# A change to a kernel

A Trainium2 kernel in Tile. Each change is traced through the code before it is run; then its result is given, and at the end why.

## The inputs

From the reference program:

~~~python
D_MODEL = 1024
BATCH = 1
SEQ = 256
DEPTH = 2
CHUNK = 64
Q_BLOCK = 128
NORM_EPS = 1e-6
NEG_INF = -1e30
N_EVEN = (DEPTH + 1) // 2
N_ODD = DEPTH // 2
RWKV_HEAD_DIM = 64
RWKV_WIDTH = D_MODEL // 2
RWKV_HEADS = RWKV_WIDTH // RWKV_HEAD_DIM
DECAY_LORA = 64
ICLR_LORA = 64
GATE_LORA = 160
RWKV_GN_EPS = 1e-5 * RWKV_HEAD_DIM
RWKV_SPLITS = (RWKV_WIDTH, 2 * RWKV_WIDTH, 3 * RWKV_WIDTH,
               3 * RWKV_WIDTH + DECAY_LORA, 3 * RWKV_WIDTH + DECAY_LORA + ICLR_LORA)
RWKV_COLS = 3 * RWKV_WIDTH + DECAY_LORA + ICLR_LORA + GATE_LORA
S5_WIDTH = D_MODEL - RWKV_WIDTH
S5_GROUP = 16
S5_GROUPS = S5_WIDTH // S5_GROUP
S5_STATE = 64
S5_DT_MIN = 1e-3
S5_DT_MAX = 1e-1
IN_COLS = RWKV_COLS + S5_WIDTH
MIX_WIDTH = RWKV_WIDTH + S5_WIDTH
DIFF_HEAD_DIM = 64
DIFF_V_DIM = 2 * DIFF_HEAD_DIM
DIFF_HEADS = D_MODEL // DIFF_V_DIM
DIFF_WIDTH = DIFF_HEADS * DIFF_V_DIM
MEM_LEN = 256
MEM_HEADS = 4
MEM_HEAD_DIM = D_MODEL // MEM_HEADS
D_FF = 2816
N_EXPERTS = 8
TOP_K = 2
~~~

The reference program's inputs, by name, type and shape:

~~~text
x: float32 [1, 256, 1024]
mem: float32 [1, 256, 1024]
norm_mix: float32 [2, 1024]
norm_xattn: float32 [2, 1024]
norm_mem: float32 [2, 1024]
norm_ffn: float32 [2, 1024]
xa_w_q: float32 [2, 1024, 1024]
xa_w_kv: float32 [2, 1024, 2048]
xa_q_gain: float32 [2, 256]
xa_k_gain: float32 [2, 256]
xa_w_o: float32 [2, 1024, 1024]
hy_w_in: float32 [1, 1024, 2336]
rw_mu: float32 [1, 1824]
rw_w0: float32 [1, 512]
rw_w_up: float32 [1, 64, 512]
rw_a0: float32 [1, 512]
rw_a_up: float32 [1, 64, 512]
rw_g_up: float32 [1, 160, 512]
rw_k_k: float32 [1, 512]
rw_k_a: float32 [1, 512]
rw_r_k: float32 [1, 8, 64]
rw_ln_w: float32 [1, 512]
rw_ln_b: float32 [1, 512]
s5_lam_re: float32 [1, 32, 64]
s5_lam_im: float32 [1, 32, 64]
s5_log_dt: float32 [1, 32]
s5_b_re: float32 [1, 32, 64, 16]
s5_b_im: float32 [1, 32, 64, 16]
s5_c_re: float32 [1, 32, 16, 64]
s5_c_im: float32 [1, 32, 16, 64]
s5_d: float32 [1, 512]
s5_w_glu: float32 [1, 512, 512]
s5_b_glu: float32 [1, 512]
hy_w_out: float32 [1, 1024, 1024]
ff_w_gate: float32 [1, 1024, 2816]
ff_w_up: float32 [1, 1024, 2816]
ff_w_down: float32 [1, 2816, 1024]
da_w_qkv: float32 [1, 1024, 3072]
da_q_gain: float32 [1, 64]
da_k_gain: float32 [1, 64]
da_lam_q1: float32 [1, 64]
da_lam_k1: float32 [1, 64]
da_lam_q2: float32 [1, 64]
da_lam_k2: float32 [1, 64]
da_sub_gain: float32 [1, 128]
da_w_o: float32 [1, 1024, 1024]
moe_w_router: float32 [1, 1024, 8]
moe_b_router: float32 [1, 8]
moe_w_gate: float32 [1, 8, 1024, 3584]
moe_w_up: float32 [1, 8, 1024, 3584]
moe_w_down: float32 [1, 8, 3584, 1024]
~~~

## The kernel

This version passes the check below. Parts that the changes do not touch are left out, as marked.

~~~python
import math
from contextlib import ExitStack
import concourse.bass as bass
import concourse.tile as tile
from concourse import mybir
from concourse._compat import with_exitstack
F32 = mybir.dt.float32
F32R = mybir.dt.float32r
I32 = mybir.dt.int32
AF = mybir.ActivationFunctionType
ALU = mybir.AluOpType
AX = mybir.AxisListType
PSUM = bass.MemoryType.PSUM
D = 1024
T = 256
# ... lines 16 to 33 left out
                  ("gm0", 8), ("gm1", 8), ("dgq", 1), ("dgk", 1), ("dsub", 1)):
    COLS[_name] = (_at, _at + _n)
    _at += _n
NCOLS = _at
def _layout(spec):
    d, at = {}, 0
    for name, n in spec:
        d[name] = (at, at + n)
        at += n
# ... lines 43 to 49 stand in the diff
    dbg = dbg or {}
    def pool(name, bufs, **kw):
        return ctx.enter_context(tc.tile_pool(name=name, bufs=bufs, **kw))
    const = pool("const", 1)
    sm = pool("sm", 3)
    W = {}
    def scoped(cx, name, bufs, **kw):
        return cx.enter_context(tc.tile_pool(name=name, bufs=bufs, reuse_waits="tile", **kw))
    def weight_pools(cx, raw, split, per=4):
        W["per"] = per
        W["raw"] = scoped(cx, "rawp", raw)
        W["spl"] = scoped(cx, "wp", split)
    ps_fl = pool("ps_fl", 2, space=PSUM)
    cst = const.tile([128, NCONST], F32, name="cst")
    cols = const.tile([128, NCOLS], F32, name="cols")
# ... lines 65 to 67 left out
    def col(name, i=0):
        lo, hi = COLS[name]
        return cols[:, lo + i:lo + i + 1]
# ... lines 71 to 73 left out
    def bcast_row(ap_row, n):
        return bass.AP(tensor=ap_row.tensor, offset=ap_row.offset, ap=[[0, 128], [1, n]])
    def chunks(src, nk=8, cw=512):
        per = W["per"]
        for r in range(0, nk, per):
            raw = W["raw"].tile([128, per * cw], F32, name="raw", tag="raw")
            nc.sync.dma_start(raw, src[:, r * cw:(r + per) * cw])
            for g in range(0, per, 2):
                wh = W["spl"].tile([128, 2 * cw], F32R, name="wh", tag="wh")
                wl = W["spl"].tile([128, 2 * cw], F32R, name="wl", tag="wl")
                rv = raw[:, g * cw:(g + 2) * cw]
                nc.scalar.activation(wh, rv, AF.Copy)
                nc.vector.tensor_tensor(wl, rv, wh, op=ALU.subtract)
                for j in range(2):
                    yield r + g + j, wh[:, j * cw:(j + 1) * cw], wl[:, j * cw:(j + 1) * cw]
    def mm3(out, lt, r, start, stop, **kw):
        nc.tensor.matmul(out, lhsT=lt[0], rhs=r[0], start=start, stop=False, **kw)
        nc.tensor.matmul(out, lhsT=lt[0], rhs=r[1], start=False, stop=False, **kw)
        nc.tensor.matmul(out, lhsT=lt[1], rhs=r[0], start=False, stop=stop, **kw)
    def mm(out, lt, r, start=True, stop=True, **kw):
        nc.tensor.matmul(out, lhsT=lt, rhs=r, start=start, stop=stop, **kw)
    def rsqrt_small(dst, src, n, scale, eps, sm=sm):
        t = sm.tile([128, n], F32, name="rsq", tag="rsq")
        nc.gpsimd.tensor_scalar(t, src, scale, eps, op0=ALU.mult, op1=ALU.add)
        nc.gpsimd.tensor_tensor(dst, t, mhalf[:, :n], op=ALU.pow)
    def norm(src, gain, jp, inplace=False):
        hn = jp.tile([128, D], F32, name="hn", tag="hn")
        ss = sm.tile([128, 1], F32, name="ss", tag="ss")
        nc.scalar.activation(hn, src, AF.Square, accum_out=ss)
        if inplace:
            hn = src
        rs = sm.tile([128, 1], F32, name="rs", tag="rs")
        rsqrt_small(rs, ss, 1, 1.0 / D, EPS)
        nc.vector.scalar_tensor_tensor(hn, src, rs, gain, op0=ALU.mult, op1=ALU.mult)
        return hn
    def transpose_split(src, dh, dl, c0, b, psp, tag, n=8):
        for g in range(0, n, 4):
            pt = psp.tile([128, 4, 128], F32, name="pt", tag=tag)
            for c in range(4):
                nc.tensor.transpose(pt[:, c], src[:, (g + c) * 128:(g + c + 1) * 128], ident)
            s = slice(c0 + g, c0 + g + 4)
            t = slice(b * 128, (b + 1) * 128)
            nc.scalar.activation(dh[:, s, t], pt, AF.Copy)
            nc.vector.tensor_tensor(dl[:, s, t], pt, dh[:, s, t], op=ALU.subtract)
# ... lines 118 to 120 left out
    def norm_T(i, srcs, xtp, jp, psp, inplace=False):
        g = jp.tile([128, D], F32, name="gain", tag="gain")
        nc.sync.dma_start(g, bcast_row(a["gains"][i:i + 1, :], D))
# ... lines 124 to 127 left out
    def tok_linear(xt, wsrc, evac, ntiles, psp, tag):
        for n in range(ntiles):
            p = [psp.tile([128, 512], F32, name="pm", tag=tag) for b in range(2)]
            for k, wh, wl in chunks(wsrc[n]):
                for b in range(2):
                    t = slice(b * 128, (b + 1) * 128)
                    mm3(p[b], (xt[0][:, k, t], xt[1][:, k, t]), (wh, wl), k == 0, k == 7)
            for b in range(2):
                evac(n, b, p[b])
    f2 = "p a b -> p (a b)"
    def bc(x, n):
        return x[:, None, :].to_broadcast([128, n, x.shape[1]])
    cright = ExitStack()
    fkp = scoped(cright, "fkp", 1, side="right")
    frw = scoped(cright, "frw", 2, side="right")
    fwp = scoped(cright, "fwp", 3, side="right")
# ... lines 144 to 155 stand in the diff
    rp = scoped(ca, "rp", 1)
    cs_ = ExitStack()
    sp = scoped(cs_, "sp", 1)
    x0 = sp.tile([128, 2, D], F32, name="x0")
    for b in range(2):
        nc.sync.dma_start(x0[:, b], a["x"][b * 128:(b + 1) * 128, :])
    nc.sync.dma_start(cst, a["consts"])
    xt = norm_T(0, [x0[:, b] for b in range(2)], rp, sp, ps_tr, True)
    nc.sync.dma_start(cols, a["cols"])
    hcst = hk.tile([128, NHCONST], F32, name="hcst")
    nc.sync.dma_start(hcst, a["hconsts"])
    def H(name):
        lo, hi = HCONST[name]
        return hcst[:, lo:hi]
    def feat_linear(src, groups, cw=512):
        for k, wh, wl in chunks(src, 8, cw):
            for p, m0, width, first in groups:
                mm3(p, (wh[:, m0:m0 + width], wl[:, m0:m0 + width]), (xt[0][:, k], xt[1][:, k]),
                    k == 0 and first, k == 7, skip_group_check=True)
    n16 = [0]
    def p16():
        n16[0] += 1
        return s5.tile([128, 16], F32, name=f"s5c{n16[0]}")
    def c16(name):
        lo, hi = COLS[name]
        return cols[:, lo:hi]
    gts, gstt, gtt = nc.gpsimd.tensor_scalar, nc.vector.scalar_tensor_tensor, nc.gpsimd.tensor_tensor
    rho, fr, fh, fl = [p16() for _ in range(4)]
    halfpi = s5.tile([128, 1], F32, name="halfpi")
    cpad = s5.tile([128, 2, 16, 32], F32, name="cpad")
    sbw = s5.tile([128, 2, 4, 128], F32, name="sbw")
    nc.sync.dma_start(sbw, a["s5_b"])
    def s5_constants():
# ... lines 189 to 206 left out
        gstt(fl, fh, -PI_A, rr, op0=ALU.mult, op1=ALU.add)
        gstt(fl, fh, -(PI_B + PI_C), fl, op0=ALU.mult, op1=ALU.add)
        gts(fl, fl, 1.0 / TWO_PI, None, op0=ALU.mult)
# ... lines 210 to 233 left out
        nc.sync.dma_start(scw, a["s5_c"])
# ... lines 235 to 238 left out
        gtt(x1, scw[:, 0], b16(cr), op=ALU.mult)
        gtt(x2, scw[:, 1], b16(ci), op=ALU.mult)
        for o in (0, 1):
            s = slice(o * 64, o * 64 + 64)
            gtt(cpad[s, 0, :, o * 16:o * 16 + 16], x1[s], x2[s], op=ALU.subtract)
        gtt(x1, scw[:, 0], b16(ci), op=ALU.mult)
        gtt(x2, scw[:, 1], b16(cr), op=ALU.mult)
        for o in (0, 1):
            s = slice(o * 64, o * 64 + 64)
# ... lines 248 to 255 stand in the diff
                wh = fwp.tile([128, 512], F32R, name="fwh", tag="fwh")
                wl = fwp.tile([128, 512], F32R, name="fwl", tag="fwl")
                rv = raw[:, j * 512:(j + 1) * 512]
                if gain is None:
                    nc.scalar.activation(wh, rv, AF.Copy)
                    nc.vector.tensor_tensor(wl, rv, wh, op=ALU.subtract)
                else:
                    g = col(gain, r + j)
                    nc.scalar.activation(wh, rv, AF.Copy, scale=g)
                    nc.vector.scalar_tensor_tensor(wl, rv, g, wh, op0=ALU.mult, op1=ALU.subtract)
                yield r + j, wh, wl
# ... lines 267 to 270 left out
    def memory_norm():
        for b in range(2):
# ... lines 273 to 283 left out
            transpose_split(mem, mth, mtl, 0, b, ps_fl, "fl")
    def memory_kv(l):
# ... lines 286 to 288 left out
        nc.gpsimd.tensor_tensor(gg, cols[:, lo:hi], cols[:, lo2:hi2], op=ALU.mult)
        for n in range(4):
            p = [ps_fl.tile([128, 512], F32, name="pf", tag="fl") for b in range(2)]
            for k, wh, wl in fchunks(a["wkv"][4 * l + n], 8, f"gm{l}"):
                for b in range(2):
                    t = slice(b * 128, (b + 1) * 128)
                    mm3(p[b], (mth[:, k, t], mtl[:, k, t]), (wh, wl), k == 0, k == 7)
            for b in range(2):
# ... lines 297 to 302 left out
                for j in range(2):
                    js = slice(j * 256, j * 256 + 256)
# ... lines 305 to 307 left out
                for j in range(2):
                    js = slice(j * 256, j * 256 + 256)
                    nc.scalar.activation(kx[:, js], p[b][:, js], AF.Copy, scale=rs[:, j:j + 1])
                pt = ps_fl.tile([128, 2, 2, 128], F32, name="ptf", tag="fl")
# ... lines 312 to 317 left out
    def low_priority(fn, by=100000):
        at = tc.cur_priority
# ... lines 320 to 326 left out
    cs_.close()
    zp = scoped(ca, "zp", 2)
    wk = scoped(ca, "wk", 5)
    low_priority(memory_work)
    wlr = rp.tile([128, 512], F32, name="wlr")
    nc.sync.dma_start(wlr[0:64], a["w_up"])
    nc.sync.dma_start(wlr[64:128], a["a_up"])
    gup = rp.tile([128, 2, 512], F32, name="gup")
    nc.sync.dma_start(gup[:, 0], a["g_up"][0:128, :])
    nc.sync.dma_start(gup[0:32, 1], a["g_up"][128:160, :])
    hcol = rk.tile([128, 12], F32, name="hcol")
    w0c = COLS["w0"][0]
    nc.vector.tensor_scalar(hcol[:, 0:8], cols[:, w0c:w0c + 8], 0.5, None, op0=ALU.mult)
    bgc = COLS["b_glu"][0]
    nc.vector.tensor_scalar(hcol[:, 8:12], cols[:, bgc:bgc + 4], 0.5, None, op0=ALU.mult)
# ... lines 342 to 344 left out
    for o in (0, 1):
        s = slice(o * 64, o * 64 + 64)
        nc.gpsimd.tensor_copy(rksel[s, :, o:o + 1], cols[s, rkc:rkc + 4, None])
    uT = s5.tile([128, 4, T], F32, name="uT")
    yb = uT
    def s5_scan():
        iota = C("iota")
        for m in range(4):
            py = ps_s5.tile([128, T], F32, name="py", tag="s5")
            for q in range(4):
                j = 4 * m + q
                rows = slice(32 * q, 32 * q + 32)
                ta = s5w.tile([128, T], F32, name="ta", tag="ta")
                tb_ = s5w.tile([128, T], F32, name="tb", tag="tb")
                sc = s5w.tile([128, 2, T], F32, name="scs", tag="scs")
# ... lines 360 to 363 left out
                gstt(ta, iota, jc(fl), tb_, op0=ALU.mult, op1=ALU.subtract)
# ... lines 365 to 368 left out
                pbu = ps_s5.tile([128, 2, T], F32, name="pbu", tag="s5")
                for ri in range(2):
                    mm(pbu[:, ri], sbw[rows, ri, m], uT[rows, m])
                xc = s5w.tile([128, 2, T], F32, name="xc", tag="xc")
                z = s5w.tile([128, 2, T], F32, name="zz", tag="zz")
# ... lines 374 to 385 left out
                for ri in range(2):
                    mm(py[rows], cpad[:, ri, j], xc[:, ri], ri == 0, ri == 1)
            nc.vector.scalar_tensor_tensor(yb[:, m], uT[:, m], col("s5_d", m), py, op0=ALU.mult, op1=ALU.add)
            t1 = s5w.tile([128, T], F32, name="t1", tag="ta")
# ... lines 390 to 394 left out
    p = [ps_mm.tile([128, 2, T], F32, name="pm", tag="mm") for _ in range(2)]
    feat_linear(a["hy"][3], [(p[m // 2][:, m % 2], m * 128, 128, m % 2 == 0) for m in range(4)])
# ... lines 397 to 399 left out
    zm = rp.tile([128, 3, T + 1], F32, name="zm")
    nc.gpsimd.memset(zm[:, :, 0:1], 0.0)
    p = [ps_mm.tile([128, 512], F32, name="pm", tag="mm") for _ in range(2)]
    feat_linear(a["hy_m"], ((p[0][:, 0:T], 0, 128, True), (p[0][:, T:], 128, 128, False),
# ... lines 404 to 406 left out
    def project(n):
        z = zp.tile([128, 4, T + 1], F32, name="z", tag="z")
        nc.gpsimd.memset(z[:, :, 0:1], 0.0)
        p = [ps_mm.tile([128, 2, T], F32, name="pm", tag="mm") for _ in range(2)]
        feat_linear(a["hy"][n], [(p[m // 2][:, m % 2], m * 128, 128, m % 2 == 0) for m in range(4)])
# ... lines 412 to 422 left out
    zr = rp.tile([128, 3, T], F32, name="zr")
    for i, (mu, width) in enumerate((("mu_wa", 128), ("mu_g0", 128), ("mu_g1", 32))):
# ... lines 425 to 428 left out
    sg = rp.tile([128, 2, T], F32, name="sg")
# ... lines 430 to 433 left out
    for b in range(2):
        tb = slice(b * 128, (b + 1) * 128)
        pg = ps_mm.tile([128, 512], F32, name="pm", tag="mm")
        mm(pg, sg[:, 0, tb], gup[:, 0], True, False)
        mm(pg, sg[0:32, 1, tb], gup[0:32, 1], False, True)
# ... lines 439 to 441 left out
    for br, dst in ((0, lw), (1, av)):
        s = slice(br * 64, br * 64 + 64)
        for m2 in range(2):
            p = ps_mm.tile([128, 2, T], F32, name="pm", tag="mm")
# ... lines 446 to 458 left out
    nc.vector.tensor_tensor_scan(cs.rearrange(f2), rst.rearrange(f2), lw.rearrange(f2), 0.0, op0=ALU.mult, op1=ALU.add)
# ... lines 460 to 473 left out
    for b in range(2):
        for p_ in range(4):
            mm(pk[:, b, 2 * p_:2 * p_ + 2], sq[:, p_, b * 128:(b + 1) * 128], H("sel2"))
    rs = rp.tile([128, 2, 8], F32, name="rs_kk")
    t = sm.tile([128, 2, 8], F32, name="t_kk", tag="t_kk")
    nc.vector.tensor_scalar(t, pk, 1e-24, None, op0=ALU.max)
    nc.gpsimd.tensor_tensor(rs, t, mhalf[:, 0:16].rearrange("p (a b) -> p a b", a=2), op=ALU.pow)
    pr = ps_tr.tile([128, 2, 128], F32, name="pr", tag="tr")
    for b in range(2):
# ... lines 483 to 489 stand in the diff
            mm(p[:, j], sel8[0:8, 2 * m2 + j], rst_)
        s = slice(2 * m2, 2 * m2 + 2)
        nc.vector.tensor_tensor(kk[:, s], kk[:, s], p, op=ALU.mult)
    bt = rk.tile([128, 4, T], F32, name="bt")
    nc.gpsimd.tensor_tensor(bt, av, en, op=ALU.mult)
    nc.vector.tensor_tensor(bt, bt, kk, op=ALU.mult)
    ka = w4("ka")
    for m in range(4):
# ... lines 498 to 515 left out
    def tokmajor(src, name):
        d = rk.tile([128, 2, 512], F32, name=name)
        for b in range(2):
            p = ps_tr.tile([128, 4, 128], F32, name="pt", tag="tr")
            for m in range(4):
                nc.tensor.transpose(p[:, m], src[:, m, b * 128:(b + 1) * 128], ident)
            nc.scalar.activation(d[:, b], p.rearrange(f2), AF.Copy)
        return d
    vtk = tokmajor(v, "vtk")
    ktk = tokmajor(kt, "ktk")
    btk = tokmajor(bt, "btk")
    ca.close()
# ... lines 528 to 544 stand in the diff
    bd32 = H("bd32").rearrange("p (a c) -> p a c", a=4)
    bd64 = H("bd64").rearrange("p (a c) -> p a c", a=2)
    hs = lambda hd: slice(hd * 64, hd * 64 + 64)
    def head_matrices(b, q, xs0, os0):
        tb = slice(b * 128, (b + 1) * 128)
        def ps(*shape):
            return ps_bm.tile([128, *shape], F32, name="pm", tag="bm")
        n2 = u4.tile([128, 4, 2, 128], F32, name="n2", tag="n2")
        arb = u4.tile([128, 4, 128], F32, name="arb", tag="arb")
        a2 = u1.tile([128, 4, 2, 128], F32, name="a2", tag="a2")
        for j in range(4):
            hd = 4 * q + j
            p_, o = hd // 2, (hd % 2) * 64
            s = slice(o, o + 64)
            p = ps(4, 128)
            mm(p[:, 0], ar[s, p_, 0, tb], bt[s, p_, tb])
            mm(p[:, 1], bt[s, p_, tb], ar[s, p_, 1, tb])
            mm(p[:, 2:4], kt[s, p_, tb], ar[s, p_, :, tb])
            nc.vector.tensor_tensor(n2[:, j], p[:, 0:1].to_broadcast([128, 2, 128]), mask_n, op=ALU.mult)
            nc.vector.tensor_tensor(arb[:, j], p[:, 1], mask_a[:, 0], op=ALU.mult)
            nc.vector.tensor_tensor(a2[:, j], p[:, 2:4], mask_a[:, 1:3], op=ALU.mult)
        for i, dst in ((0, xs0), (1, os0)):
            p = ps(256)
            for j in range(4):
                mm(p[:, hs(j)], a2[:, j, i], vtk[:, b, hs(4 * q + j)])
            nc.scalar.activation(dst[:, q * 256:(q + 1) * 256], p, AF.Copy)
        yield
        w, yd = H("eye32")[:, None, :].to_broadcast([128, 4, 32]), None
        for l in range(5):
            p = ps(4, 32)
            for j in range(4):
                mm(p[:, j], n2[:, j, 0], w[:, j])
            qq = u4.tile([128, 4, 32], F32, name="qq", tag="qq")
            nc.vector.tensor_tensor(qq, p, bc(lev[:, l], 4), op=ALU.mult)
            yield
            if l:
                p = ps(4, 32)
                for j in range(4):
                    mm(p[:, j], yd[:, j], qq[:, j])
                nc.vector.tensor_tensor(w, w, p, op=ALU.add)
# ... lines 585 to 593 stand in the diff
            yd = u4.tile([128, 4, 128], F32, name="yd", tag="yd")
            nc.scalar.activation(yd, p, AF.Copy)
            yield
        w64 = u4.tile([128, 4, 2, 32], F32, name="w64", tag="w64")
        nc.vector.tensor_tensor(w64, w[:, :, None, :].to_broadcast([128, 4, 2, 32]),
                                bd64[:, None].to_broadcast([128, 4, 2, 32]), op=ALU.mult)
# ... lines 600 to 606 stand in the diff
        for j in range(4):
            mm(p[:, j], yd[:, j], q64[:, j])
        yt = u4.tile([128, 4, 64], F32, name="yt", tag="yt")
        nc.vector.tensor_tensor(yt, w64.rearrange("p a b c -> p a (b c)"), p, op=ALU.add)
        return arb, yt
    def all_matrices():
        xo = [[u2.tile([128, 512], F32, name=n, tag=n) for n in ("xs0", "os0")] for _ in range(2)]
        gens = {(b, q): head_matrices(b, q, *xo[b]) for b in range(2) for q in range(2)}
        res = {}
        while len(res) < 4:
            for k, g in gens.items():
                if k not in res:
                    try:
                        next(g)
                    except StopIteration as e:
# ... lines 622 to 630 stand in the diff
            tcs = slice(step * 64, step * 64 + 64)
            if step:
                px = ps_bm.tile([128, 512], F32, name="pm", tag="bm")
                for p_ in range(4):
                    mm(px[rows, p_ * 128:p_ * 128 + 128], ar[:, p_, 0, tcs], states[step][:, p_])
                nc.vector.tensor_tensor(xs0[rows], xs0[rows], px[rows], op=ALU.add)
            pu = ps_bm.tile([128, 512], F32, name="pm", tag="bm")
            for hd in range(8):
                mm(pu[rows, hs(hd)], yts[hd // 4][rows, hd % 4], xs0[rows, hs(hd)])
            nc.scalar.activation(us[rows], pu[rows], AF.Copy, scale=-1.0)
            if step < 3:
                pS = ps_bm.tile([128, 4, 128], F32, name="pm", tag="bm")
                for p_ in range(4):
                    ps_ = slice(p_ * 128, p_ * 128 + 128)
                    mm(pS[:, p_], ktk[rows, b, ps_], vtk[rows, b, ps_], start=True, stop=False)
                    mm(pS[:, p_], btk[rows, b, ps_], us[rows, ps_], start=False, stop=True)
                sn, so = rs2.tile([128, 4, 128], F32, name="S", tag="S"), states[step]
                states[step + 1] = sn
                for p_ in range(4):
                    dc = ec[:, p_, step, 64:65]
# ... lines 651 to 657 stand in the diff
            step = 2 * b + c
            rows = slice(c * 64, c * 64 + 64)
            if step:
                for p_ in range(4):
                    mm(po[rows, p_ * 128:p_ * 128 + 128], ar[:, p_, 1, step * 64:step * 64 + 64], states[step][:, p_],
                       start=False, stop=True, skip_group_check=True)
        g8 = lambda x: x.rearrange("p (h v) -> p h v", h=8)
        b8 = lambda x: x[:, :, None].to_broadcast([128, 8, 64])
        oc = os0
        nc.vector.tensor_tensor(oc, oc, po, op=ALU.add)
        st = sm.tile([128, 8], F32, name="st", tag="st8")
        nc.vector.tensor_reduce(st, g8(oc), axis=AX.X, op=ALU.add)
        nc.vector.tensor_scalar(st, st, 1.0 / 64, None, op0=ALU.mult)
        nc.vector.tensor_tensor(g8(oc), g8(oc), b8(st), op=ALU.subtract)
        sqo = u1.tile([128, 512], F32, name="sqo", tag="sqo")
        nc.scalar.activation(sqo, oc, AF.Square)
        vs = sm.tile([128, 8], F32, name="vs", tag="st8")
        nc.vector.tensor_reduce(vs, g8(sqo), axis=AX.X, op=ALU.add)
        rso = sm.tile([128, 8], F32, name="rso", tag="st8")
# ... lines 677 to 692 stand in the diff
        nc.vector.scalar_tensor_tensor(gl, yb, 0.5, gh, op0=ALU.mult, op1=ALU.subtract)
        p = [ps_s5.tile([128, 2, T], F32, name="pm", tag="s5") for _ in range(2)]
        for k, wh, wl in fchunks(a["w_glu"], 4):
            for m in range(4):
                ms = slice(m * 128, m * 128 + 128)
                mm3(p[m // 2][:, m % 2], (wh[:, ms], wl[:, ms]), (gh[:, k], gl[:, k]),
                    k == 0 and m % 2 == 0, k == 3, skip_group_check=True)
        for m in range(4):
            t1 = s5w.tile([128, T], F32, name="t1", tag="ta")
# ... lines 702 to 707 left out
        nc.scalar.activation(ymix_h[:, 4:8], yb, AF.Copy)
        nc.vector.tensor_tensor(ymix_l[:, 4:8], yb, ymix_h[:, 4:8], op=ALU.subtract)
    s5_gate()
    cx.close()
    ce = ExitStack()
    hp = ctx.enter_context(tc.tile_pool(name="hp", bufs=1, reuse_waits="tile"))
    h = hp.tile([128, 2, D], F32, name="h")
    for b in range(2):
        nc.sync.dma_start(h[:, b], a["x"][b * 128:(b + 1) * 128, :])
    hb = [h[:, b] for b in range(2)]
    def add_h(n, b, p):
        s = slice(n * 512, (n + 1) * 512)
        nc.vector.tensor_tensor(h[:, b, s], h[:, b, s], p, op=ALU.add)
    ep = lambda name, bufs: scoped(ce, name, bufs)
# ... lines 722 to 729 stand in the diff
    aw = ep("aw", 2)
    def dump(name):
        if name in dbg:
            for b in range(2):
                nc.sync.dma_start(dbg[name][b * 128:(b + 1) * 128, :], h[:, b])
    def cross_attention(l):
        kT = kvp.tile([128, 2, 2, 4, 128], F32, name="kT", tag="kT")
        vm = kvp.tile([128, 2, D], F32, name="vm", tag="vm")
        for i in range(4):
            nc.sync.dma_start(kT[:, i // 2, i % 2].rearrange(f2), kdr[l][i])
# ... lines 740 to 742 left out
        def evac(n, b, p):
            qx = aw.tile([128, 512], F32, name="qx", tag="kx")
            ss = sm.tile([128, 2], F32, name="ssq", tag="ss2")
            for j in range(2):
                js = slice(j * 256, j * 256 + 256)
# ... lines 748 to 778 left out
            po = ps_tr.tile([128, 4, 128], F32, name="pt", tag="tr")
            for j in range(2):
                for e in range(2):
                    c0 = (2 * n + j) * 256 + e * 128
                    for mc in range(2):
                        mm(po[:, 2 * j + e], vm[:, mc, c0:c0 + 128], pT[:, 2 * j + mc], mc == 0, mc == 1)
            s, t = slice(4 * n, 4 * n + 4), slice(b * 128, (b + 1) * 128)
            nc.scalar.activation(ot[0][:, s, t], po, AF.Copy)
            nc.vector.tensor_tensor(ot[1][:, s, t], po, ot[0][:, s, t], op=ALU.subtract)
        tok_linear(xt, a["wq"][2 * l:2 * l + 2], evac, 2, ps_mm, "mm")
        tok_linear(ot, a["wo"][2 * l:2 * l + 2], add_h, 2, ps_mm, "mm")
    def dense_ffn():
        xt = norm_T(6, hb, xtp, jp, ps_tr)
        pd = [[ps_mm.tile([128, 512], F32, name="pm", tag="mm") for _ in range(2)] for _ in range(2)]
        def down(i, hh, hl):
            for c, wh, wl in chunks(a["wdn"][i], 4):
                kk, half = c // 2, c % 2
                for b in range(2):
                    t = slice(b * 128, (b + 1) * 128)
                    mm3(pd[b][half], (hh[:, kk, t], hl[:, kk, t]), (wh, wl), i == 0 and kk == 0, i == 10 and kk == 1)
        prev = None
        for i in range(11):
            p = [ps_tr.tile([128, 2, T], F32, name="pgu", tag="tr"), ps_tr.tile([128, 2, T], F32, name="pgu", tag="tr")]
            for k, wh, wl in chunks(a["wgu"][i]):
                for m in range(2):
                    for gu in range(2):
                        c0 = gu * 256 + m * 128
                        mm3(p[m][:, gu], (wh[:, c0:c0 + 128], wl[:, c0:c0 + 128]), (xt[0][:, k], xt[1][:, k]),
# ... lines 807 to 819 left out
        for b in range(2):
            for n in range(2):
                add_h(n, b, pd[b][n])
    def diff_attention():
# ... lines 824 to 853 left out
        def heads(n, b, p):
# ... lines 855 to 863 left out
            nk = 128 * (b + 1)
            po = ps_mm.tile([128, 4, 128], F32, name="pod", tag="mm")
            hg = 512 // nk
            for j0 in range(0, 4, hg):
                lgs, sus = [], []
                for c in range(2):
                    rows = slice(c * 64, c * 64 + 64)
                    sc = ps_tr.tile([128, hg, nk], F32, name="scd", tag="tr")
                    for j in range(hg):
                        mm(sc[:, j], qT[rows, j0 + j], kT[rows, 4 * n + j0 + j, 0:nk])
                    lg = aw.tile([128, hg, nk], F32, name="lg", tag=f"pr{c}")
                    for j in range(hg):
                        i = 2 * (j0 + j) + c
                        nc.vector.scalar_tensor_tensor(lg[:, j], sc[:, j], rs[:, i:i + 1],
                                                       ali[:, 4 * n + j0 + j, 128 * b:128 * b + nk],
# ... lines 879 to 900 left out
                for j in range(hg):
                    hd = 4 * n + j0 + j
                    for c in range(b + 1):
                        mm(po[:, j0 + j], aT[:, j, c], vd[:, c, hd * 128:(hd + 1) * 128], c == 0, c == b)
            on = aw.tile([128, 4, 128], F32, name="on", tag="kx")
            nc.scalar.activation(on, po, AF.Square)
# ... lines 907 to 910 left out
            nc.vector.tensor_tensor(on, po, r4[:, :, None].to_broadcast([128, 4, 128]), op=ALU.mult)
# ... lines 912 to 914 left out
            s, t = slice(4 * n, 4 * n + 4), slice(b * 128, (b + 1) * 128)
# ... lines 916 to 930 left out
                nc.scalar.activation(kT[:, 4 * n:4 * n + 4, b * 128:(b + 1) * 128], pt, AF.Copy, scale=gg)
        tok_linear(xt, a["wqkv"], evac, 6, ps_mm, "mm")
        tok_linear(ot, a["wdo"], add_h, 2, ps_mm, "mm")
    cross_attention(0)
    dump("h0b")
    dense_ffn()
    dump("h0c")
    cl = ExitStack()
    memp = scoped(cl, "memp", 1)
# ... lines 940 to 946 stand in the diff
    dump("h1b")
    ce.close()
    cm = ExitStack()
    mp = lambda name, bufs: scoped(cm, name, bufs)
    m1 = mp("m1", 1)
    mx2 = mp("mx2", 2)
    g = m1.tile([128, D], F32, name="gain7")
    nc.sync.dma_start(g, bcast_row(a["gains"][7:8, :], D))
    wr = m1.tile([128, 8, 8], F32, name="wr")
    nc.sync.dma_start(wr, a["w_router"])
    br = m1.tile([128, 8], F32, name="br")
    nc.sync.dma_start(br, bcast_row(a["b_router"][0:1, :], 8))
# ... lines 959 to 967 left out
    pf = m1.tile([128, 2, 8, 128], F32R, name="pf")
    gfl = m1.tile([128, 2, 8], F32, name="gfl")
    def route(b):
# ... lines 971 to 973 left out
        lp_ = ps_fl.tile([128, 8], F32, name="lgp", tag="fl")
# ... lines 975 to 1006 left out
        rp_ = ps_fl.tile([128, 8], F32, name="rkp", tag="fl")
# ... lines 1008 to 1011 left out
        for e in range(8):
            (nc.gpsimd if e > 3 else v).tensor_scalar(pf[:, b, e], iota128, rank[:, b, e:e + 1], sel[:, b, e:e + 1],
# ... lines 1014 to 1016 left out
    cp = ps_fl.tile([128, 8], F32, name="cnt", tag="fl")
# ... lines 1018 to 1026 left out
    dk = lambda name, bufs: scoped(ck, name, bufs)
# ... lines 1028 to 1031 left out
    def gather(pr):
        gh = xg.tile([128, 8, 256], F32R, name="gh", tag="gh")
        gl = xg.tile([128, 8, 256], F32R, name="gl", tag="gl")
        for k2 in range(4):
            p = ps_tr.tile([128, 2, 256], F32, name="pgt", tag="tr")
            for j in range(2):
                ks = slice((2 * k2 + j) * 128, (2 * k2 + j + 1) * 128)
                i = 0
                for src in (hnh, hnl):
                    for b in range(2):
                        mm(p[:, j], src[:, b, ks], pf[:, b, 2 * pr:2 * pr + 2].rearrange("p a c -> p (a c)"),
                           i == 0, i == 3)
                        i += 1
            s = slice(2 * k2, 2 * k2 + 2)
# ... lines 1046 to 1048 left out
    def expert(e, gx):
        es = slice((e % 2) * 128, (e % 2 + 1) * 128)
        pt = ps_tr.tile([128, 2, 128], F32, name="ptp", tag="tr")
        for b in range(2):
            nc.tensor.transpose(pt[:, b], pf[:, b, e].bitcast(F32), ident)
# ... lines 1054 to 1056 left out
        for b in range(2):
            mm(pg, pf[:, b, e], gate[:, b, e], b == 0, b == 1)
# ... lines 1059 to 1061 left out
        pd = [ps_fl.tile([128, 512], F32, name="pd", tag="fl") for _ in range(2)]
        def down(s, th, tl):
            for c, wh, wl in chunks(a["md"][7 * e + s]):
                kk, half = c // 2, c % 2
                mm3(pd[half], (th[:, kk], tl[:, kk]), (wh, wl), s == 0 and kk == 0, s == 6 and kk == 3)
        prev = None
        for s in range(7):
            p = [ps_mm.tile([128, 512], F32, name="pgu", tag="mm") for _ in range(2)]
            for i, src in enumerate((a["mg"], a["mu"])):
                for k, wh, wl in chunks(src[7 * e + s]):
                    mm3(p[i], (gx[0][:, k, es], gx[1][:, k, es]), (wh, wl), k == 0, k == 7)
# ... lines 1073 to 1088 left out
        for half in range(2):
            hs = slice(half * 512, half * 512 + 512)
            nc.scalar.activation(yh[:, hs], pd[half], AF.Copy, scale=gs[:, 0:1])
            nc.vector.scalar_tensor_tensor(yl[:, hs], pd[half], gs[:, 0:1], yh[:, hs], op0=ALU.mult, op1=ALU.subtract)
        return pT, yh, yl
    def scatter(pT, yh, yl):
        for half in range(2):
            hs = slice(half * 512, half * 512 + 512)
# ... lines 1097 to 1109 left out
    ck.close()
    flag = nc.values_load(over[0:1, 0:1], skip_runtime_bounds_check_because="a comparison's 0 or 1")
    with tc.If(flag > 0):
        with ExitStack() as co:
            wo_ = co.enter_context(tc.tile_pool(name="ovw", bufs=3))
            o1p = co.enter_context(tc.tile_pool(name="ov1", bufs=1))
            for e in range(N_EXP):
# ... lines 1117 to 1140 left out
                pd = [ps_fl.tile([128, 512], F32, name="pd2", tag="fl") for _ in range(2)]
                for s in range(7):
                    p = [ps_mm.tile([128, 512], F32, name="po4", tag="mm") for _ in range(2)]
                    for i, src in enumerate((a["mg"], a["mu"])):
                        w = wo_.tile([128, 8, 512], F32, name="ow", tag="ow")
                        nc.sync.dma_start(w.rearrange("p a b -> p (a b)"), src[7 * e + s])
# ... lines 1147 to 1158 left out
                    for kk in range(4):
                        for half in range(2):
                            mm(pd[half], ta[:, kk], w[:, kk, half], s == 0 and kk == 0, s == 6 and kk == 3)
                ys = o1p.tile([128, D], F32, name="ys", tag="ys")
                for half in range(2):
                    hs = slice(half * 512, half * 512 + 512)
                    nc.scalar.activation(ys[:, hs], pd[half], AF.Copy, scale=gs)
                    for b in range(2):
                        p = ps_tr.tile([128, 512], F32, name="po6", tag="tr")
                        mm(p, pT[:, b], ys[:, hs])
                        nc.vector.tensor_tensor(h[:, b, hs], h[:, b, hs], p, op=ALU.add)
# ... lines 1170 to 1176 stand in the diff
    import numpy as np
    f = np.float32
    i = np.arange(128)
    r, q = i[:, None], i[None, :]
    def fill(layout, n, parts):
        c = np.zeros((128, n), f)
        for name, v in parts.items():
            lo, hi = layout[name]
            c[:v.shape[0], lo:hi] = v
        return c
    c = fill(CONST, NCONST, {"ident": np.eye(128, dtype=f), "iota": np.tile(np.arange(T, dtype=f), (128, 1)),
                             "tri": (r < q).astype(f)})
    chunk = r // 64 == q // 64
    incl, strict = (chunk & (r <= q)).astype(f), (chunk & (r < q)).astype(f)
    n32 = ((r // 32 == q // 32) & (q < r)).astype(f)
    off = (chunk & (r % 64 >= 32) & (q % 64 < 32)).astype(f)
    lev = []
    t = 32 * (r // 32) + np.arange(32)[None, :]
    for b in (1, 2, 4, 8, 16):
        lev.append(-((t // (2 * b) == r // (2 * b)) & (t // b % 2 == 1) & (r // b % 2 == 0)).astype(f))
    s8 = np.zeros((8, 4, 128), f)
    for p in range(4):
        s8[2 * p, p, :64] = 1
        s8[2 * p + 1, p, 64:] = 1
    hc = fill(HCONST, NHCONST, {
        "mask_n": np.concatenate([n32, off], 1), "mask_a": np.concatenate([incl, strict, incl], 1),
# ... lines 1203 to 1210 stand in the diff
    dist = np.abs(q - k).astype(np.float32)
    slopes = (2.0 ** (-8.0 * np.arange(1, 9) / 8)).astype(np.float32)
    bias = -slopes[:, None, None] * dist
    bias = np.where((k // 64) <= (q // 64), bias, np.float32(-1e30)).astype(np.float32)
    b0 = bias[:, 0:128, 0:128].transpose(1, 0, 2)
    b1 = bias[:, 128:256, :].transpose(1, 0, 2)
    return np.concatenate([b0, b1], 2).reshape(128, 8 * 384)
def _pack(inputs):
    import numpy as np
    I = {k: np.asarray(v) for k, v in inputs.items()}
    f = np.float32
    def tok(w, nb=512):
        K, N = w.shape
        return np.ascontiguousarray(w.reshape(K // 128, 128, N // nb, nb).transpose(2, 1, 0, 3)).reshape(N // nb, 128, -1)
    def c4(v):
        return v.reshape(-1, 128).T
# ... lines 1227 to 1229 left out
    a["gains"] = np.concatenate([I["norm_mix"], I["norm_xattn"], I["norm_mem"], I["norm_ffn"]], 0)
    hy = I["hy_w_in"][0]
    k_, r_, v_, u_ = hy[:, 512:1024], hy[:, 0:512], hy[:, 1024:1536], hy[:, 1824:2336]
    a["hy"] = np.concatenate([tok(w) for w in (k_, r_, v_, u_)], 0)
    a["hy_m"] = tok(np.ascontiguousarray(hy[:, 1536:1824]), 288)[0]
    mu = I["rw_mu"][0]
    cols = np.zeros((128, NCOLS), f)
    def put(name, v):
        lo, hi = COLS[name]
        cols[:v.shape[0], lo:hi] = v
# ... lines 1240 to 1247 left out
    put("r_k", c4(I["rw_r_k"][0].reshape(-1)))
    put("s5_d", c4(I["s5_d"][0]))
    put("b_glu", c4(I["s5_b_glu"][0]))
    put("lam_re", c4(I["s5_lam_re"][0].reshape(-1)))
    put("lam_im", c4(I["s5_lam_im"][0].reshape(-1)))
    put("log_dt", c4(np.repeat(I["s5_log_dt"][0], 64)))
    for l in range(2):
        put(f"gq{l}", c4(I["xa_q_gain"][l]))
        put(f"gk{l}", c4(I["xa_k_gain"][l]))
        put(f"gm{l}", c4(I["norm_mem"][l]))
    put("dgq", np.tile(I["da_q_gain"][0], 2)[:, None])
# ... lines 1259 to 1265 stand in the diff
    a["ln"] = np.stack([I["rw_ln_w"][0], I["rw_ln_b"][0]])
    sb = np.zeros((2, 4, 4, 2, 16, 2, 64), f)
    for ri, n in enumerate(("s5_b_re", "s5_b_im")):
        bm = I[n][0].reshape(4, 4, 2, 64, 16)
        for g in range(2):
            sb[ri, :, :, g, :, g, :] = bm[:, :, g].transpose(0, 1, 3, 2)
    a["s5_b"] = sb.reshape(2, 4, 128, 128).transpose(2, 0, 1, 3)
    a["s5_c"] = np.stack([I[n][0].reshape(16, 2, 16, 64).transpose(1, 3, 0, 2).reshape(128, 16, 16)
                          for n in ("s5_c_re", "s5_c_im")], 1)
    a["w_glu"] = tok(I["s5_w_glu"][0])[0]
    a["hy_out"] = tok(I["hy_w_out"][0])
    cat = lambda ws, nb=512: np.concatenate([tok(w, nb) for w in ws], 0)
    a["wkv"], a["wq"], a["wo"] = cat(I["xa_w_kv"]), cat(I["xa_w_q"]), cat(I["xa_w_o"])
    gt, ut = (I[n][0].reshape(8, 128, 11, 256).transpose(2, 1, 0, 3) for n in ("ff_w_gate", "ff_w_up"))
    a["wgu"] = np.concatenate([gt, ut], 3).reshape(11, 128, 4096)
    a["wdn"] = I["ff_w_down"][0].reshape(11, 2, 128, D).transpose(0, 2, 1, 3).reshape(11, 128, 2 * D)
# ... lines 1282 to 1284 left out
    a["lam"] = np.stack([I["da_lam_" + n][0] for n in ("q1", "k1", "q2", "k2")])
    a["alibi"] = _alibi()
    a["w_router"] = I["moe_w_router"][0].reshape(8, 128, 8).transpose(1, 0, 2)
    a["b_router"] = I["moe_b_router"]
    for n, m in (("mg", "gate"), ("mu", "up")):
        a[n] = I["moe_w_" + m][0].reshape(8, 8, 128, 7, 512).transpose(0, 3, 2, 1, 4).reshape(56, 128, 4096)
    a["md"] = I["moe_w_down"][0].reshape(8, 7, 4, 128, D).transpose(0, 1, 3, 2, 4).reshape(56, 128, 4096)
    return {k: np.ascontiguousarray(a[k]) for k in _INS}
def kernel(**inputs):
    import numpy as np
# ... lines 1295 to 1303 left out
    return np.asarray(r.results[0]["out"]).reshape(1, T, D)
~~~

## The check

Each version is built for the chip and then run in the instruction-level simulator with its race detector on. The run must end, and the outputs must be finite and agree with the reference within bounds. A version can fail by a data race, a semaphore race, a deadlock, NaN or inf, wrong values, a read of memory that it has not written, or a refusal by the build. The simulator fills memory that was never written with NaN and refuses most reads of bytes that still belong to an earlier tile. Tile gives a tile its slot at its first write; tiles of one tag take their slots in the order in which the code first writes them, while other ready work may be reordered; a deadlock over slots is found when the kernel is built.

## Change 1, to the kernel above

~~~diff
--- before.py
+++ after.py
@@ -43,7 +43,7 @@
     return d, at
 CONST, NCONST = _layout((("ident", 128), ("iota", 256), ("tri", 128)))
 HCONST, NHCONST = _layout((("mask_n", 256), ("mask_a", 384), ("lev", 160), ("bd32", 128), ("bd64", 64),
-                           ("eye32", 32), ("bd", 128), ("sel2", 2), ("sel8", 512)))
+                           ("eye32", 32), ("bd", 128), ("sel2", 2)))
 @with_exitstack
 def kernel_body(ctx: ExitStack, tc: tile.TileContext, a: dict, out: bass.AP, dbg=None):
     nc = tc.nc
@@ -144,12 +144,12 @@
     fs2 = scoped(cright, "fs2", 2, side="right")
     smf = scoped(cright, "smf", 2, side="right")
     cx = ExitStack()
+    s5w = scoped(cx, "s5w", 2)
+    s5 = scoped(cx, "s5", 1)
     hk = scoped(cx, "hk", 1)
     rk = scoped(cx, "rk", 1)
-    s5 = scoped(cx, "s5", 1)
     ca = ExitStack()
     ps_s5 = scoped(cx, "ps_s5", 2, space=PSUM)
-    s5w = scoped(cx, "s5w", 2)
     ps_mm = scoped(ca, "ps_mm", 2, space=PSUM)
     ps_tr = scoped(ca, "ps_tr", 2, space=PSUM)
     weight_pools(ca, 4, 2, 2)
@@ -248,8 +248,8 @@
             nc.vector.scalar_tensor_tensor(cpad[s, 1, :, o * 16:o * 16 + 16], x1[s], -1.0, x2[s],
                                            op0=ALU.mult, op1=ALU.subtract)
     s5_constants()
-    def fchunks(src, nk=8, gain=None):
-        for r in range(0, nk, 2):
+    def fchunks(src, nk=8, gain=None, order=None):
+        for r in order or range(0, nk, 2):
             raw = frw.tile([128, 1024], F32, name="fraw", tag="fraw")
             nc.sync.dma_start(raw, src[:, r * 512:(r + 2) * 512])
             for j in range(2):
@@ -483,7 +483,8 @@
         nc.tensor.transpose(pr[:8, b], rs[:, b], ident)
     rst_ = rp.tile([8, T], F32, name="rst_")
     nc.scalar.activation(rst_, pr[:8].rearrange(f2), AF.Copy)
-    sel8 = H("sel8").rearrange("p (a b) -> p a b", a=4)
+    sel8 = rp.tile([8, 4, 128], F32, name="sel8")
+    nc.sync.dma_start(sel8.rearrange(f2), a["sel8"])
     for m2 in range(2):
         p = ps_mm.tile([128, 2, T], F32, name="pm", tag="mm")
         for j in range(2):
@@ -528,17 +529,12 @@
     cym = ExitStack()
     ymp = scoped(cym, "ymp", 1, side="right")
     ymix_h, ymix_l = new_xt(ymp)
-    ps_bm = scoped(cx, "ps_bm", 4, space=PSUM)
-    un = scoped(cx, "un", 2)
+    ps_bm = scoped(cx, "ps_bm", 3, space=PSUM)
+    ps_po = scoped(cx, "ps_po", 1, space=PSUM)
     u2 = scoped(cx, "u2", 2)
     rs2 = scoped(cx, "rs2", 2)
-    rb = scoped(cx, "rb", 1)
     u4 = scoped(cx, "u4", 4)
     u1 = scoped(cx, "u1", 1)
-    lnw = rb.tile([128, 512], F32, name="lnw")
-    nc.sync.dma_start(lnw, bcast_row(a["ln"][0:1, :], 512))
-    lnb = rb.tile([128, 512], F32, name="lnb")
-    nc.sync.dma_start(lnb, bcast_row(a["ln"][1:2, :], 512))
     lev = H("lev").rearrange("p (l c) -> p l c", l=5)
     mask_n = H("mask_n").rearrange("p (a c) -> p a c", a=2)
     mask_a = H("mask_a").rearrange("p (a c) -> p a c", a=3)
@@ -585,9 +581,10 @@
             else:
                 w0_, w = w, u4.tile([128, 4, 32], F32, name="w2", tag="w2")
                 nc.vector.tensor_tensor(w, w0_, qq, op=ALU.add)
-            wd = un.tile([128, 4, 4, 32], F32, name="wd", tag="wd")
+            wd = u4.tile([128, 4, 4, 32], F32, name="wd", tag="wd")
             nc.vector.tensor_tensor(wd, w[:, :, None, :].to_broadcast([128, 4, 4, 32]),
                                     bd32[:, None].to_broadcast([128, 4, 4, 32]), op=ALU.mult)
+            yield
             p = ps(4, 128)
             for j in range(4):
                 nc.tensor.transpose(p[:, j], wd[:, j].rearrange(f2), ident)
@@ -600,7 +597,7 @@
         p = ps(4, 64)
         for j in range(4):
             mm(p[:, j], n2[:, j, 1], w64[:, j].rearrange(f2))
-        q64 = u1.tile([128, 4, 64], F32, name="q64", tag="q64")
+        q64 = u1.tile([128, 4, 64], F32, name="q64", tag="sqo")
         nc.scalar.activation(q64, p, AF.Copy, scale=-1.0)
         yield
         p = ps(4, 64)
@@ -622,9 +619,8 @@
                         res[k] = e.value
         return [([res[b, q][0] for q in range(2)], [res[b, q][1] for q in range(2)], *xo[b]) for b in range(2)]
     states = [None] * 4
-    def block_recurrence(b, arbs, yts, xs0, os0):
-        tb = slice(b * 128, (b + 1) * 128)
-        us = u1.tile([128, 512], F32, name="us", tag="us")
+    def block_states(b, arbs, yts, xs0, os0):
+        us = u2.tile([128, 512], F32, name="us", tag="us")
         for c in range(2):
             step = 2 * b + c
             rows = slice(c * 64, c * 64 + 64)
@@ -651,7 +647,10 @@
                     nc.vector.scalar_tensor_tensor(sn[:, p_], pS[:, p_], dc, H("bd"), op0=ALU.mult, op1=ALU.mult)
                     if step:
                         nc.vector.scalar_tensor_tensor(sn[:, p_], so[:, p_], dc, sn[:, p_], op0=ALU.mult, op1=ALU.add)
-        po = ps_bm.tile([128, 512], F32, name="pm", tag="bm")
+        return us
+    def block_output(b, arbs, os0, us, ln):
+        tb = slice(b * 128, (b + 1) * 128)
+        po = ps_po.tile([128, 512], F32, name="po", tag="po")
         for hd in range(8):
             mm(po[:, hs(hd)], arbs[hd // 4][:, hd % 4], us[:, hs(hd)], start=hd == 0, stop=False, skip_group_check=True)
         for c in range(2):
@@ -677,16 +676,21 @@
         rsqrt_small(rso, vs, 8, 1.0 / 64, GN_EPS)
         bv = u1.tile([128, 512], F32, name="bv", tag="bv")
         nc.gpsimd.tensor_tensor(g8(bv), g8(vtk[:, b]), b8(bon[:, b]), op=ALU.mult)
-        nc.gpsimd.tensor_tensor(bv, bv, lnb, op=ALU.add)
+        nc.gpsimd.tensor_tensor(bv, bv, ln[:, 1], op=ALU.add)
         nc.vector.tensor_tensor(g8(oc), g8(oc), b8(rso), op=ALU.mult)
-        nc.vector.tensor_tensor(oc, oc, lnw, op=ALU.mult)
+        nc.vector.tensor_tensor(oc, oc, ln[:, 0], op=ALU.mult)
         nc.vector.tensor_tensor(oc, oc, bv, op=ALU.add)
         nc.vector.tensor_tensor(oc, oc, gt[:, b], op=ALU.mult)
         if "ya" in dbg:
             nc.sync.dma_start(dbg["ya"][tb, :], oc)
-        transpose_split(oc, ymix_h, ymix_l, 0, b, ps_bm, "bm", n=4)
-    for b, m in enumerate(all_matrices()):
-        block_recurrence(b, *m)
+        transpose_split(oc, ymix_h, ymix_l, 0, b, ps_po, "po", n=4)
+    mats = all_matrices()
+    ln = u1.tile([128, 2, 512], F32, name="ln", tag="a2")
+    for i in range(2):
+        nc.sync.dma_start(ln[:, i], bcast_row(a["ln"][i:i + 1, :], 512))
+    us = [block_states(b, *mats[b]) for b in range(2)]
+    for b in range(2):
+        block_output(b, mats[b][0], mats[b][3], us[b], ln)
     def s5_gate():
         gh, gl = ymix_h[:, 4:8], ymix_l[:, 4:8]
         nc.scalar.activation(gh, yb, AF.Copy, scale=0.5)
@@ -722,8 +726,19 @@
     ps_mm = pool("ps_mm2", 4, space=PSUM)
     ps_tr = pool("ps_tr2", 2, space=PSUM)
     weight_pools(ce, 3, 3)
-    tok_linear((ymix_h, ymix_l), a["hy_out"], add_h, 2, ps_mm, "mm")
+    py = [[(ps_mm if n else ps_fl).tile([128, 512], F32, name="pf", tag="mm" if n else "fl") for b in range(2)]
+          for n in range(2)]
+    for half in (1, 0):
+        for n in range(2):
+            for k, wh, wl in fchunks(a["hy_out"][n], order=range(4 * half, 4 * half + 4, 2)):
+                for b in range(2):
+                    t = slice(b * 128, (b + 1) * 128)
+                    mm3(py[n][b], (ymix_h[:, k, t], ymix_l[:, k, t]), (wh, wl), k == 4, k == 3)
+    for b in range(2):
+        for n in range(2):
+            add_h(n, b, py[n][b])
     cym.close()
+    cright.close()
     xtp = ep("xtp", 2)
     kvp = ep("kvp", 1)
     jp = ep("jp", 1)
@@ -940,7 +955,6 @@
     diff_attention()
     dump("h1a")
     cl.close()
-    cright.close()
     ck = ExitStack()
     raw_moe = ck.enter_context(tc.tile_pool(name="rawm", bufs=5, reuse_waits="tile", side="right"))
     cross_attention(1)
@@ -1170,7 +1184,7 @@
             for b in range(2):
                 nc.sync.dma_start(out[b * 128:(b + 1) * 128, :], h[:, b])
     cm.close()
-_INS = ["x", "gains", "cols", "consts", "hconsts", "hy_m", "hy", "w_up", "a_up", "g_up", "ln", "s5_b", "s5_c", "w_glu", "hy_out",
+_INS = ["x", "gains", "cols", "consts", "hconsts", "sel8", "hy_m", "hy", "w_up", "a_up", "g_up", "ln", "s5_b", "s5_c", "w_glu", "hy_out",
         "mem", "wkv", "wq", "wo", "wgu", "wdn", "lam", "alibi", "wqkv", "wdo",
         "w_router", "b_router", "mg", "mu", "md"]
 def _constants():
@@ -1203,8 +1217,8 @@
         "lev": np.concatenate(lev, 1), "bd32": (r // 32 == q // 32).astype(f),
         "bd64": (r // 32 % 2 == np.arange(64)[None, :] // 32).astype(f),
         "eye32": (r % 32 == np.arange(32)[None, :]).astype(f), "bd": chunk.astype(f),
-        "sel2": np.stack([i < 64, i >= 64], 1).astype(f), "sel8": s8.reshape(8, 512)})
-    return c, hc
+        "sel2": np.stack([i < 64, i >= 64], 1).astype(f)})
+    return c, hc, s8.reshape(8, 512)
 def _alibi():
     import numpy as np
     q, k = np.arange(T)[:, None], np.arange(T)[None, :]
@@ -1259,7 +1273,7 @@
     put("dgk", np.tile(I["da_k_gain"][0], 2)[:, None])
     put("dsub", I["da_sub_gain"][0][:, None])
     a["cols"] = cols
-    a["consts"], a["hconsts"] = _constants()
+    a["consts"], a["hconsts"], a["sel8"] = _constants()
     a["w_up"] = I["rw_w_up"][0]
     a["a_up"] = I["rw_a_up"][0]
     a["g_up"] = I["rw_g_up"][0]
~~~

### Trace

1. Hunks in order.
- `HCONST` loses `sel8` (512 columns); `hcst` shrinks by 2048 bytes a partition.
- Pools `s5w` and `s5` open before `hk` and `rk` in `cx`.
- `fchunks` gains `order`.
- `sel8` becomes an `rp` tile [8,4,128] filled by DMA from `a["sel8"]`.
- `ps_bm` goes from 4 to 3 banks; `ps_po` (1 bank) is new; `un` and `rb` go, with `lnw` and `lnb`.
- `wd` moves to `u4` (4 slots) and a `yield` follows its write.
- `q64` stays in `u1` (1 slot) but takes tag `sqo`.
- `block_recurrence` splits into `block_states` and `block_output`; `us` moves to `u2`; `po` and the final transposes use `ps_po`.
- `ln` [128,2,512] takes tag `a2` in `u1`.
- The `hy_out` projection is unrolled over `fchunks` with four accumulators in `ps_fl` and `ps_mm`; `cright.close()` moves up.
- `_INS`, `_constants` and `_pack` carry `sel8`.

2. `sel8`: who writes the bytes? `_constants` returns `c, hc, s8.reshape(8, 512)`, `_pack` stores the third as `a["sel8"]`, and `_INS` names it. The DMA `nc.sync.dma_start(sel8.rearrange(f2), a["sel8"])` fills [8, 512], and `mm(p[:, j], sel8[0:8, 2 * m2 + j], rst_)` reads a [8,128] stationary operand against [8,256], both starting at partition 0. The old `H("sel8")` is gone. The declarations of the DRAM inputs are left out. Nothing is wrong in the printed lines.

3. Pool order. `s5w` and `s5` are still in `cx`, below `ca`, and `ca` closes before the `u` pools open. On the right, the order is `cright`'s pools, then `ymp`; `cym.close()` precedes `cright.close()`, so the stack order holds. The printed later code calls `chunks`, not `fchunks`, so the early close strands no printed reader.

4. PSUM count. During `ca`: `ps_fl` 2, `ps_s5` 2, `ps_mm` 2, `ps_tr` 2, which is 8. After it: 2 + 2 + 3 + 1 = 8. After `cx.close()`: 2 + 4 + 2 = 8. The bank total fits, so the question is whether three `bm` slots suffice for the interleaving.

5. Interleaving of `head_matrices`. `all_matrices` runs four generators g1 to g4 round robin, one `next(g)` each, and each has the same yields. With the new `yield`, a segment is: `wd` written, yield; next segment: `p = ps(4, 128)`, transposes, `yd` copied from `p`, yield. `wd` then has four live tiles and `u4` has four slots; no stall there. In this segment `p` is evacuated into `yd`, which also has four slots. The other `ps(4, 32)` tiles in the level loop go to `qq` (four slots) or are added into `w`. Three banks are enough up to the end of level 4, because each evacuation waits on nothing that is traced later.

6. The next segment is different: `p = ps(4, 64)` (call it A), `q64 = u1.tile(..., tag="sqo")`, `nc.scalar.activation(q64, p, AF.Copy, scale=-1.0)`, then `yield`. Only after it come `p = ps(4, 64)` (call it B) and `mm(p[:, j], yd[:, j], q64[:, j])`. The traced order of tag `bm` is therefore A1, A2, A3, A4, B1, B2, B3, B4, and of tag `sqo` it is q1, q2, q3, q4. Does one `q64` slot stall the round?

7. By hand with three `bm` slots. A1, A2 and A3 are written to slots 0, 1, 2. q1 takes the only `sqo` slot and A1 is copied out, which frees slot 0. A4 is the next `bm` tile in code order and takes slot 0. Now q2 needs the `sqo` slot, which q1 holds until its last reader, the four matmuls into B1. A2, A3 and A4 hold all three `bm` slots, and each is released only after its copy into q2, q3 or q4. B1 needs a `bm` slot. So B1 waits for A2's release, A2's release waits for q2, q2 waits for q1's release, and q1's release waits for B1. The cycle is closed.

8. Does the old count escape it? With four slots: A1 to A4 fill 0 to 3, q1 frees slot 0, B1 takes it, q1 is released, q2 is written, A2 is freed, B2 follows, and so on. So the earlier `bufs` of 4 was exactly enough, and the drop to 3 removes the spare slot. Can reordering save the new version? B1 cannot be first written before A4, since tiles of one tag are first written in code order. A2, A3 and A4 have no reader other than the `q64` copies. The tag rename from `q64` to `sqo` keeps one slot, because `u1` has `bufs` 1. Nothing else ever frees a slot of either tag, as `sqo` and the other `bm` users (`px`, `pu`, `pS`) come later in code. The finding stands on every schedule.

9. The remaining places, briefly. `rs2` has two slots while `S` for steps 1, 2 and 3 is now read in `block_output`. The third waits for the matmul of `block_output(0)` on `states[1]`, which besides that state needs only `us[0]`, `arbs`, `ar` and `ps_po`; that work can run ahead, so no cycle is shown. `ln` takes the `a2` slot after the last `a2` reader, with the same 4096 bytes. `us` has two slots for two blocks.

10. `ps_po`: the tiles run po, pt, po, pt; each is read out before the next is needed, and `n=4` gives one `pt` per block.

11. `hy_out`: `order` is range(4,8,2), then range(0,4,2), so k runs 4,5,6,7,0,1,2,3. `start` falls at k == 4 and `stop` at k == 3. Each accumulator is a whole 2 KiB bank. The PSUM page of the Trainium skill says a `first_mm` clears the bits of its whole bank on the written quadrants, so with one group per bank no other group is harmed.

12. Weighing. The arithmetic and the data paths look sound in the printed lines. The one certain fault is the slot cycle among three `bm` banks and the single `q64` slot. It is met while slots are allocated, when the kernel is built, before any value is computed. The forecast is a deadlock found by the build.

Verdict before the run: it deadlocks (chance of passing: 5 in 100).

### Result

The version deadlocked.

~~~text
DeadlockException: Deadlock detected!
Tile bv_3373 (needed by I-3374, InstTensorTensor from kernel.py::678) is waiting for a slot of tag 'bv' (without tag= or offset=, a tile's tag is its name) of pool 'u1' (bufs=1); all of that tag's slots are held by bv_3329.
Tile q64_3142 (needed by I-3143, InstActivation from kernel.py::601) is waiting for a slot of tag 'sqo' of pool 'u1' (bufs=1); all of that tag's slots are held by q64_3133.
Tile pm_3162 (needed by I-3163, InstMatmult from kernel.py::94) is waiting for a slot of tag 'bm' of pool 'ps_bm' (bufs=3); all of that tag's slots are held by pm_3137, pm_3146, pm_3155.
Tile fraw_3617 (needed by I-3618, InstDMACopy from kernel.py::254) is waiting for a slot of tag 'fraw' (without tag= or offset=, a tile's tag is its name) of pool 'frw' (bufs=2); all of that tag's slots are held by fraw_3573, fraw_3595.
Tile fwh_3585 (needed by I-3587, InstActivation from kernel.py::260) is waiting for a slot of tag 'fwh' (without tag= or offset=, a tile's tag is its name) of pool 'fwp' (bufs=3); all of that tag's slots are held by fwh_3553, fwh_3563, fwh_3575.
If the tiles on a line above must be live at the same time, raise bufs= for their tag or give some of them another tag.
  line 1315, in kernel: with tile.TileContext(nc, schedule_with_timeline_sim=True) as tc:
~~~

## Trying a fix

Step 7 found this fault: q64_3142 waits for q64_3133 in the only 'sqo' slot, while pm_3137, pm_3146 and pm_3155 hold all three 'bm' banks against pm_3162. Four q64 slots are needed; the four idle 'wd' slots supply them without more SBUF.

~~~diff
--- before.py
+++ after.py
@@ -598,5 +598,5 @@
         for j in range(4):
             mm(p[:, j], n2[:, j, 1], w64[:, j].rearrange(f2))
-        q64 = u1.tile([128, 4, 64], F32, name="q64", tag="sqo")
+        q64 = u4.tile([128, 4, 64], F32, name="q64", tag="wd")
         nc.scalar.activation(q64, p, AF.Copy, scale=-1.0)
         yield
~~~

Each q64 now takes a slot whose last wd was read by transposes traced a round earlier, so all four copies can drain their banks before the first B tile needs one. A q64 needs 1024 bytes of a 2048-byte slot, so no space is added. The bv, fraw and fwh waits are likely downstream. Risks left are the two S slots, whose third tile needs block_output(0) to run ahead, and a fault hidden in the early cright.close(). Chance of passing: 84 in 100.

The patched version passed the check.

The run confirms that the cycle over `q64` and the `bm` banks was the only fault the check found; the patched version was not run on a chip. The patch cures it and keeps every `yield` and all three banks; `q64` stops sharing `sqo` and shares `wd` instead. "Four q64 slots are needed" is false: with two, A4 and B1 take the banks that A1 and A2 free. Two slots under a tag of its own in `u2` would therefore also break this cycle, for 2048 bytes more per partition; that version was not built, so whether SBUF has room for it is not shown.

## Why change 1 failed

The deciding rule, that tiles of one tag are first written in code order, is stated in the check; a `bm` tile of the next round cannot pass one still unwritten. Before the change the same `yield` and a single `q64` slot stood there, but `ps_bm` had four slots, so B1 took the bank that A1 freed while A2 to A4 held the rest.

On a chip. The build stops while the instructions are being ordered, so no program exists and nothing reaches a chip.

The trace in hindsight. The forecast was right. Steps 6 and 7 decided it, and step 8 added that the earlier four slots were just enough. Steps 9 to 11 found no fault in the two `rs2` slots, `ln` in tag `a2`, `ps_po` and the order of `hy_out`; the patched version keeps all of these and passes, so they do not fail the check. Step 2 noted that the declarations of the DRAM inputs are left out; the patched version passes with them as they stand.

To carry over. When a change lowers the slot count of a tag, interleave the generators in code order and count the tiles live across each `yield`: the three producers still waiting after the first is copied out, plus the consumer's own tile, must be covered (four slots here) when a one-slot tag sits between them.
